# A change to a kernel

A Trainium2 kernel in Tile. Each change is traced through the code before it is run; then its result is given, and at the end why.

## The inputs

From the reference program:

~~~python
D_MODEL = 2048
BATCH = 1
SEQ = 256
DEPTH = 2
DEC_BATCH = 8
DEC_SEQ = 8
PAST_LEN = 2048
PAGE_SIZE = 128
GLA_HEADS = 4
GLA_KEY_DIM = D_MODEL // 2
GLA_VAL_DIM = D_MODEL
GLA_HEAD_K = GLA_KEY_DIM // GLA_HEADS
GLA_HEAD_V = GLA_VAL_DIM // GLA_HEADS
GLA_GATE_RANK = 16
GLA_GATE_TAU = 16.0
GLA_CHUNK = 64
GLA_IN_WIDTH = 2 * GLA_KEY_DIM + 2 * GLA_VAL_DIM + GLA_GATE_RANK
SG_WIDTH = D_MODEL
SG_GROUPS = 8
SG_GROUP_DIM = SG_WIDTH // SG_GROUPS
SG_CHUNK = 128
D_FF = 4 * D_MODEL
N_MIXERS = 2
N_GLA = (DEPTH + 1) // 2
N_SG = DEPTH // 2
DEEPNORM_ALPHA = (2.0 * DEPTH) ** 0.25
DEEPNORM_BETA = (8.0 * DEPTH) ** -0.25
LN_EPS = 1e-5
HEAD_NORM_EPS = 1e-6
kernel_name = "gla_gmlp_hybrid_deepnorm_step"
_drawn_inputs = setup_inputs
def setup_inputs(seed: int = 0) -> dict:
    key = jax.random.key(seed)
    ks = jax.random.split(key, 24)
    nrm = lambda k, shape, s: jax.random.normal(k, shape, jnp.float32) * s
    return {
        "x_prompt": nrm(ks[0], (BATCH, SEQ, D_MODEL), 1.0),
        "x_sample": nrm(ks[1], (DEC_BATCH, DEC_SEQ, D_MODEL), 1.0),
        "state_gla": nrm(ks[2], (N_GLA, DEC_BATCH, GLA_HEADS, GLA_HEAD_K, GLA_HEAD_V), 1.0),
        "gla_w_in": nrm(ks[3], (N_GLA, D_MODEL, GLA_IN_WIDTH), D_MODEL ** -0.5),
        "gla_w_gate": nrm(ks[4], (N_GLA, GLA_GATE_RANK, GLA_KEY_DIM), GLA_GATE_RANK ** -0.5),
        "gla_b_gate": nrm(ks[5], (N_GLA, GLA_KEY_DIM), 0.1),
        "gla_norm_g": 1.0 + nrm(ks[6], (N_GLA, GLA_HEADS, GLA_HEAD_V), 0.02),
        "gla_w_out": nrm(ks[7], (N_GLA, GLA_VAL_DIM, D_MODEL), GLA_VAL_DIM ** -0.5 * DEEPNORM_BETA),
        "sg_w_in": nrm(ks[8], (N_SG, D_MODEL, 2 * SG_WIDTH), D_MODEL ** -0.5),
        "sg_b_in": nrm(ks[9], (N_SG, 2 * SG_WIDTH), 0.02),
        "sg_v_norm_g": 1.0 + nrm(ks[10], (N_SG, SG_WIDTH), 0.02),
        "sg_v_norm_b": nrm(ks[11], (N_SG, SG_WIDTH), 0.02),
        "sg_w_spatial": nrm(ks[12], (N_SG, SG_GROUPS, SG_CHUNK, SG_CHUNK), SG_CHUNK ** -0.5),
        "sg_b_spatial": 1.0 + nrm(ks[13], (N_SG, SG_GROUPS, SG_CHUNK), 0.02),
        "sg_w_out": nrm(ks[14], (N_SG, SG_WIDTH, D_MODEL), SG_WIDTH ** -0.5 * DEEPNORM_BETA),
        "mlp_w1": nrm(ks[15], (DEPTH, D_MODEL, D_FF), D_MODEL ** -0.5),
        "mlp_w2": nrm(ks[16], (DEPTH, D_FF, D_MODEL), D_FF ** -0.5 * DEEPNORM_BETA),
        "ln1_g": 1.0 + nrm(ks[17], (DEPTH, D_MODEL), 0.02),
        "ln1_b": nrm(ks[18], (DEPTH, D_MODEL), 0.02),
        "ln2_g": 1.0 + nrm(ks[19], (DEPTH, D_MODEL), 0.02),
        "ln2_b": nrm(ks[20], (DEPTH, D_MODEL), 0.02),
    }
def setup_inputs(seed=0):
    import zlib
    import numpy as np
    out = dict(_drawn_inputs(seed))
    spreads = {}
    factors = {'gla_norm_g': 22.099, 'sg_v_norm_g': 8.079, 'sg_v_norm_b': 8.262, 'sg_b_spatial': 26.13}
    for name, (base, spread) in spreads.items():
        noise = np.random.default_rng([zlib.crc32(name.encode()), seed]).standard_normal(out[name].shape)
        drawn = base * np.exp(spread * noise) if base else spread * noise
        out[name] = __import__('jax').numpy.asarray(drawn.astype(out[name].dtype))
    for name, factor in factors.items():
        out[name] = (out[name] * factor).astype(out[name].dtype)
    return out
~~~

## The kernel

This version passes the check below.

~~~python
from contextlib import ExitStack
import concourse.bass as bass
import concourse.tile as tile
from concourse import mybir
from concourse._compat import with_exitstack
from concourse.masks import make_identity
F32 = mybir.dt.float32
F32R = mybir.dt.float32r
I32 = mybir.dt.int32
AF = mybir.ActivationFunctionType
ALU = mybir.AluOpType
AX = mybir.AxisListType
P = 128
D = 2048
KT = D // P
TP = 256
DB, DS = 8, 8
T = TP + DB * DS
TW = T + 2
H = 4
DK, DV = 256, 512
CH = 64
NCH = TP // CH
ALPHA = (2.0 * 2) ** 0.25
LN_EPS = 1e-5
HEAD_EPS = 1e-6
TAU = 16.0
UK = 4
UN = 256
NU = KT // UK
V_BG, V_NG = 0, 8
V_L1G, V_L1B, V_L2G, V_L2B = 24, 56, 88, 120
V_SB, V_SG, V_SBB = 152, 184, 200
V_N = 216
class Ring:
    def __init__(self, pool, tag):
        self.pool, self.tag = pool, tag
class Side:
    def __init__(self, steps, units):
        self.steps, self.units = list(steps), units
    def __call__(self):
        n = -(-len(self.steps) // max(self.units, 1))
        self.units -= 1
        for _ in range(n):
            self.steps.pop(0)()
    def flush(self):
        while self.steps:
            self.steps.pop(0)()
@with_exitstack
def step_kernel(ctx: ExitStack, tc: tile.TileContext, A):
    nc = tc.nc
    uid = [0]
    def nm(s):
        uid[0] += 1
        return f"{s}_{uid[0]}"
    cp = ctx.enter_context(tc.tile_pool(name="cp", bufs=1))
    big = ctx.enter_context(tc.tile_pool(name="big", bufs=1))
    wraw = ctx.enter_context(tc.tile_pool(name="wraw", bufs=3))
    wa = ctx.enter_context(tc.tile_pool(name="wa", bufs=4))
    mm = ctx.enter_context(tc.tile_pool(name="mm", bufs=4, space=bass.MemoryType.PSUM))
    gl = ctx.enter_context(tc.tile_pool(name="gl", bufs=4, space=bass.MemoryType.PSUM))
    rings = [Ring(wa, "a")]
    turn = [0]
    def mmtile(n=T):
        return mm.tile([P, n], F32, tag="mm", name=nm("mm"), padded_shape=[P, 512])
    def gltile(n=512):
        return gl.tile([P, n], F32, tag="gl", name=nm("gl"), padded_shape=[P, 512])
    vec = cp.tile([P, V_N], F32, tag="vec", name="vec")
    nc.gpsimd.dma_start(vec[:], A["vec"])
    ident = cp.tile([P, P], F32, tag="ident", name="ident")
    make_identity(nc, ident[:])
    ones = cp.tile([P, P], F32, tag="ones", name="ones")
    nc.vector.memset(ones[:], 1.0)
    eps_l = cp.tile([P, 1], F32, tag="epsl", name="eps_l")
    nc.vector.memset(eps_l[:], LN_EPS)
    eps_h = cp.tile([P, 1], F32, tag="epsh", name="eps_h")
    nc.vector.memset(eps_h[:], HEAD_EPS)
    def col(c):
        return vec[:, c : c + 1]
    def unit(w, row0, q, col0, ring):
        raw = wraw.tile([P, UK, UN], F32, tag="raw", name=nm("raw"))
        r = row0 + q * UK * P
        nc.sync.dma_start(
            raw[:],
            w[r : r + UK * P, col0 : col0 + UN].rearrange("(k p) n -> p k n", p=P),
        )
        hi = ring.pool.tile([P, UK, UN], F32R, tag="h" + ring.tag, name=nm("wh"))
        lo = ring.pool.tile([P, UK, UN], F32R, tag="l" + ring.tag, name=nm("wl"))
        nc.scalar.copy(hi[:], raw[:])
        nc.vector.tensor_sub(lo[:], raw[:], hi[:].bitcast(F32))
        return hi, lo
    def next_ring():
        turn[0] += 1
        return rings[turn[0] % len(rings)]
    def mm3(ps, wh, wl, kk, n, rh, rl, k, c0, cn, first, last):
        s = slice(n * P, (n + 1) * P)
        x_h, x_l = rh[:, k, c0 : c0 + cn], rl[:, k, c0 : c0 + cn]
        nc.tensor.matmul(ps, wl[:, kk, s], x_h, start=first, stop=False)
        nc.tensor.matmul(ps, wh[:, kk, s], x_l, start=False, stop=False)
        nc.tensor.matmul(ps, wh[:, kk, s], x_h, start=False, stop=last)
    def group(w, row0, cols, rh, rl, evict, side=None, width=T, before=None):
        ps = [mmtile(width) for _ in range(2 * len(cols))]
        for q in range(NU):
            if before is not None:
                before(q)
            for i, c in enumerate(cols):
                wh, wl = unit(w, row0, q, c, next_ring())
                for n in range(2):
                    for kk in range(UK):
                        k = q * UK + kk
                        mm3(ps[2 * i + n][:], wh, wl, kk, n, rh, rl, k, 0, width, k == 0, k == KT - 1)
                if side is not None:
                    side()
        for n in range(2 * len(cols)):
            evict(n, ps[n])
    def rsqrt(out, src, scale, eps, eps_t, pool):
        w = pool.tile([P, T], F32, tag="nw", name=nm("nw"), bufs=1)
        y = pool.tile([P, T], F32, tag="ny", name=nm("ny"), bufs=1)
        nc.scalar.activation(y[:], src, AF.Abs_reciprocal_sqrt, bias=eps_t[:], scale=scale)
        nc.vector.tensor_scalar(w[:], src, -0.5 * scale, -0.5 * eps, op0=ALU.mult, op1=ALU.add)
        nc.vector.tensor_mul(w[:], w[:], y[:])
        nc.vector.tensor_mul(w[:], w[:], y[:])
        nc.vector.scalar_tensor_tensor(out, w[:], 1.5, y[:], op0=ALU.add, op1=ALU.mult)
    lp = l2 = z = None
    w_in = A["gla_w_in"]
    C_Q, C_K, C_V, C_R, C_G = 0, H * DK, 2 * H * DK, 2 * H * DK + H * DV, 2 * H * DK + 2 * H * DV
    def bigtile(tag, dt, name):
        return (lp if tag == "b1" else big).tile([P, KT, TW], dt, tag=tag, name=nm(name))
    def parts(pair, name):
        return bigtile(pair + "0", F32R, name + "h"), bigtile(pair + "1", F32R, name + "l")
    xh, xl = parts("a", "x")
    o_all = bigtile("b0", F32, "o_all")
    gst = ExitStack()
    gp = gst.enter_context(tc.tile_pool(name="gp", bufs=1))
    g2 = gst.enter_context(tc.tile_pool(name="g2", bufs=2))
    g3 = gst.enter_context(tc.tile_pool(name="g3", bufs=3))
    xT = A["xT"].rearrange("(k p) t -> p k t", p=P)
    for q in range(8):
        ks = slice(2 * q, 2 * q + 2)
        raw = g3.tile([P, 2, DV], F32, tag="st", name=nm("xr"))
        xr = raw[:, :, 0:T]
        nc.scalar.dma_start(xr, xT[:, ks, :])
        nc.scalar.copy(xh[:, ks, 0:T], xr)
        nc.vector.tensor_sub(xl[:, ks, 0:T], xr, xh[:, ks, 0:T].bitcast(F32))
    wgr = gp.tile([P, KT, 16], F32, tag="wgr", name="wgr")
    nc.gpsimd.dma_start(wgr[:], w_in[:, C_G : C_G + 16].rearrange("(k p) n -> p k n", p=P))
    wg2 = gp.tile([32, H * DK], F32, tag="wg2", name="wg2")
    nc.gpsimd.dma_start(wg2[0:16, :], A["gla_w_gate"])
    nc.gpsimd.dma_start(wg2[16:32, :], A["gla_w_gate"])
    smask = gp.tile([P, T], F32, tag="smask", name="smask")
    nc.vector.memset(smask[:], 1.0)
    nc.vector.memset(smask[:, 0:TP:CH], 0.0)
    nc.vector.memset(smask[:, TP:T:DS], 0.0)
    W0, W1 = TP, TP - P
    mf = gp.tile([P, W0 + W1], F32, tag="mf", name="mf")
    nc.gpsimd.memset(mf[:], 1.0)
    for c0, w in ((0, W0), (W0, W1)):
        nc.gpsimd.affine_select(out=mf[:, c0 : c0 + w], in_=mf[:, c0 : c0 + w], compare_op=ALU.is_ge, fill=0.0,
                                base=0, pattern=[[1, w]], channel_multiplier=-1)
    mask_p = gp.tile([P, W0 + W1], I32, tag="maskp", name="mask_p")
    nc.vector.tensor_copy(mask_p[:], mf[:])
    ms2 = []
    for c in range(2):
        m = gp.tile([P, 4, DS], F32, tag=f"ms{c}", name=f"ms{c}")
        nc.gpsimd.memset(m[:], 1.0)
        nc.gpsimd.affine_select(out=m[:], in_=m[:], compare_op=ALU.is_ge, fill=0.0, base=-DS * c,
                                pattern=[[-32, 4], [0, DS]], channel_multiplier=1)
        nc.gpsimd.affine_select(out=m[:], in_=m[:], compare_op=ALU.is_ge, fill=0.0, base=DS * c,
                                pattern=[[32, 4], [1, DS]], channel_multiplier=-1)
        ms2.append(m)
    nc.vector.tensor_add(ms2[0][:], ms2[0][:], ms2[1][:])
    mask_s = gp.tile([P, 4, DS], I32, tag="masks", name="mask_s")
    nc.vector.tensor_copy(mask_s[:], ms2[0][:])
    scp = gp.tile([P, W0 + W1], F32, tag="scp", name="scp")
    nc.vector.memset(scp[:], 0.0)
    scs = gp.tile([P, 2, 32], F32, tag="scs", name="scs")
    nc.vector.memset(scs[:], 0.0)
    scst = gp.tile([P, 2, P], F32R, tag="scst", name="scst")
    nc.vector.memset(scst[:].bitcast(F32), 0.0)
    QW = P + DS
    qm = gp.tile([P, 2, DB * QW], F32R, tag="qm", name="qm")
    nc.vector.memset(qm[:].bitcast(F32), 0.0)
    fac = gp.tile([P, 2, 9], F32, tag="fac", name="fac")
    nc.vector.memset(fac[:], 1.0)
    glow = gp.tile([32, T], F32, tag="glow", name="glow")
    def low_gate():
        wgp = []
        for i in range(2):
            t = g3.tile([P, 2, DV], F32R, tag="st", name=nm("wgp"))
            v = t[:].rearrange("p a (b c) -> p (a b) c", c=P)
            nc.vector.memset(t[:].bitcast(F32), 0.0)
            ks = slice(8 * i, 8 * i + 8)
            nc.scalar.copy(v[:, :, 0:16], wgr[:, ks, :])
            nc.vector.tensor_sub(v[:, :, 16:32], wgr[:, ks, :], v[:, :, 0:16].bitcast(F32))
            wgp.append(v)
        ps = gltile(T)
        for k in range(KT):
            lhs = wgp[k // 8][:, k % 8, :]
            nc.tensor.matmul(ps[:], lhs, xl[:, k, 0:T], start=(k == 0), stop=False)
            nc.tensor.matmul(ps[:], lhs, xh[:, k, 0:T], start=False, stop=(k == KT - 1))
        nc.scalar.copy(glow[:], ps[0:32, :])
    S0 = A["state"]
    SO = A["o_state_s"]
    def bc4(ap):
        return ap.rearrange("p (b o t) -> p b o t", b=DB, o=1)
    def chunks(ap):
        return ap.rearrange("p (n w) -> p n w", w=CH)
    class Head:
        def __init__(hd, h):
            hd.h = h
            hd.eb, hd.ei, hd.ee = {}, {}, {}
        def tiles(hd):
            hd.qd = gp.tile([P, 2, T], F32, tag="qd", name=nm("qd"))
            hd.qx = gp.tile([P, 2, 5 * CH], F32, tag="qx", name=nm("qx"))
            hd.kip = gp.tile([P, 2, TP], F32, tag="kip", name=nm("kip"))
            hd.kte = gp.tile([P, 2, T], F32, tag="kte", name=nm("kte"))
            hd.kis = gp.tile([P, 2, DB, 4, DS], F32, tag="kis", name=nm("kis"))
            hd.ktp = gp.tile([P, 2, DK], F32, tag="ktp", name=nm("ktp"))
            hd.kts = gp.tile([P, 2, DK], F32R, tag="kts", name=nm("kts"))
            hd.vtp = gp.tile([P, 2, DV], F32, tag="vtp", name=nm("vtp"))
            hd.vts = gp.tile([P, 2, DV], F32R, tag="vts", name=nm("vts"))
        def gate(hd, kt):
            if kt == 0:
                hd.dec = g2.tile([P, 2, NCH + DB], F32, tag="dec", name=nm("dec"))
            f = 2 * hd.h + kt
            ps = gltile(T)
            nc.tensor.matmul(ps[:], wg2[:, f * P : (f + 1) * P], glow[:], start=True, stop=True)
            g = gp.tile([P, T], F32, tag="g", name=nm("g"))
            mn = gp.tile([P, T], F32, tag="mn", name=nm("mn"))
            nc.scalar.activation(g[:], ps[:], AF.Abs, bias=col(V_BG + f))
            nc.vector.tensor_scalar(mn[:], ps[:], col(V_BG + f), 0.0, op0=ALU.add, op1=ALU.min)
            nc.scalar.activation(g[:], g[:], AF.Exp, scale=-1.0)
            nc.scalar.activation(g[:], g[:], AF.Ln, bias=1.0)
            nc.vector.tensor_sub(mn[:], mn[:], g[:])
            b = gp.tile([P, T], F32, tag="b", name=nm("b"))
            nc.vector.tensor_tensor_scan(b[:], smask[:], mn[:], 0.0, op0=ALU.mult, op1=ALU.add)
            eb = g2.tile([P, T], F32, tag="eb", name=nm("eb"))
            ei = g2.tile([P, T], F32, tag="ei", name=nm("ei"))
            ee = g2.tile([P, T], F32, tag="ee", name=nm("ee"))
            for c0, n, w in ((0, NCH, CH), (TP, DB, DS)):
                v = b[:, c0 : c0 + n * w].rearrange("p (n w) -> p n w", w=w)
                nc.vector.tensor_sub(
                    ee[:, c0 : c0 + n * w].rearrange("p (n w) -> p n w", w=w),
                    v[:, :, w - 1 : w].to_broadcast([P, n, w]),
                    v,
                )
            nc.scalar.activation(eb[:], b[:], AF.Exp, scale=1.0 / TAU)
            nc.scalar.activation(ei[:], b[:], AF.Exp, scale=-1.0 / TAU)
            nc.scalar.activation(ee[:], ee[:], AF.Exp, scale=1.0 / TAU)
            nc.vector.tensor_copy(hd.dec[:, kt, 0:NCH], eb[:, CH - 1 : TP : CH])
            nc.vector.tensor_copy(hd.dec[:, kt, NCH:], eb[:, TP + DS - 1 : T : DS])
            hd.eb[kt] = eb
            hd.ei[kt] = ei
            hd.ee[kt] = ee
        def factors(hd):
            d1, d2, d3 = (hd.dec[:, :, c : c + 1] for c in (1, 2, 3))
            nc.vector.tensor_copy(fac[:, :, 1:2], d1)
            nc.vector.tensor_mul(fac[:, :, 2:3], d1, d2)
            nc.vector.tensor_copy(fac[:, :, 4:5], d2)
            nc.vector.tensor_copy(fac[:, :, 7:8], d3)
            nc.vector.tensor_mul(fac[:, :, 6:7], d2, d3)
            nc.vector.tensor_mul(fac[:, :, 5:6], fac[:, :, 2:3], d3)
        def ev_k(hd, kt, ps):
            ei, ee = hd.ei[kt], hd.ee[kt]
            kte = hd.kte[:, kt, :]
            nc.vector.tensor_mul(kte, ps[:], ee[:])
            nc.vector.tensor_mul(hd.kip[:, kt, :], ps[:, 0:TP], ei[:, 0:TP])
            nc.vector.tensor_mul(
                hd.kis[:, kt],
                bc4(ps[:, TP:T]).to_broadcast([P, DB, 4, DS]),
                bc4(ei[:, TP:T]).to_broadcast([P, DB, 4, DS]),
            )
            kend = gp.tile([P, TP], F32, tag="kend", name=nm("kend"))
            nc.vector.tensor_mul(chunks(kend[:]), chunks(kte[:, 0:TP]),
                                 fac[:, kt, 5:9].unsqueeze(2).to_broadcast([P, NCH, CH]))
            kst = g2.tile([P, DB, 4, DS], F32, tag="kst", name=nm("kst"))
            two = [P, DB, 2, DS]
            hi = kst[:, :, 0:2, :]
            nc.scalar.copy(hi.bitcast(F32R), bc4(kte[:, TP:T]).to_broadcast(two))
            nc.vector.tensor_sub(kst[:, :, 2:4, :], bc4(kte[:, TP:T]).to_broadcast(two), hi)
            pt = gltile()
            ks = kst[:].rearrange("p b c t -> p (b c t)")
            for blk in range(2):
                nc.tensor.transpose(pt[:, blk * P : (blk + 1) * P], kend[:, blk * P : (blk + 1) * P], ident[:])
            for g in range(2):
                nc.tensor.transpose(pt[:, TP + g * P : TP + (g + 1) * P], ks[:, g * P : (g + 1) * P], ident[:])
            cs = slice(kt * P, (kt + 1) * P)
            nc.scalar.copy(hd.ktp[:, :, cs], pt[:, 0:TP].rearrange("p (b f) -> p b f", f=P))
            nc.vector.tensor_copy(hd.kts[:, :, cs], pt[:, TP:].rearrange("p (b f) -> p b f", f=P))
        def ev_q(hd, kt, ps):
            qd = hd.qd[:, kt, :]
            nc.vector.scalar_tensor_tensor(qd, ps[:], DK ** -0.5, hd.eb[kt][:], op0=ALU.mult, op1=ALU.mult)
            qx = chunks(hd.qx[:, kt, :])
            for c0, n in ((0, 3), (3, 2)):
                nc.vector.tensor_mul(qx[:, c0 : c0 + n, :], chunks(qd[:, (NCH - n) * CH : TP]),
                                     fac[:, kt, c0 : c0 + n].unsqueeze(2).to_broadcast([P, n, CH]))
            qs = qd[:, TP:T].rearrange("p (b t) -> p b t", t=DS)
            qv = qm[:, kt, :].rearrange("p (b w) -> p b w", w=QW)
            nc.scalar.copy(qv[:, :, 0:DS], qs)
            nc.vector.tensor_sub(qv[:, :, DB * DS : DB * DS + DS], qs, qv[:, :, 0:DS].bitcast(F32))
        def ev_v(hd, vt, ps):
            vfm = g2.tile([P, TP], F32, tag="vfm", name=nm("vfm"))
            nc.scalar.copy(vfm[:], ps[:, 0:TP])
            vst = g2.tile([P, DB, 4, DS], F32, tag="vst", name=nm("vst"))
            two = [P, DB, 2, DS]
            hi = vst[:, :, 0::2, :]
            nc.scalar.copy(hi.bitcast(F32R), bc4(ps[:, TP:T]).to_broadcast(two))
            nc.vector.tensor_sub(vst[:, :, 1::2, :], bc4(ps[:, TP:T]).to_broadcast(two), hi)
            pt = gltile()
            vs = vst[:].rearrange("p b c t -> p (b c t)")
            for blk in range(2):
                nc.tensor.transpose(pt[:, blk * P : (blk + 1) * P], vfm[:, blk * P : (blk + 1) * P], ident[:])
            for g in range(2):
                nc.tensor.transpose(pt[:, TP + g * P : TP + (g + 1) * P], vs[:, g * P : (g + 1) * P], ident[:])
            cs = slice(vt * P, (vt + 1) * P)
            nc.scalar.copy(hd.vtp[:, :, cs], pt[:, 0:TP].rearrange("p (b f) -> p b f", f=P))
            nc.vector.tensor_copy(hd.vts[:, :, cs], pt[:, TP:].rearrange("p (b f) -> p b f", f=P))
        def project_kq(hd, side):
            h = hd.h
            def ev(n, ps):
                if n == 0:
                    side.flush()
                    hd.tiles()
                (hd.ev_k if n < 2 else hd.ev_q)(n % 2, ps)
            group(w_in, 0, (C_K + h * DK, C_Q + h * DK), xh, xl, ev, side)
        def project_v(hd):
            for v0 in (0, 2):
                group(w_in, 0, (C_V + hd.h * DV + v0 * P,), xh, xl, lambda n, ps, v0=v0: hd.ev_v(v0 + n, ps))
        def project_r(hd, side):
            hd.sr = []
            def ev(n, ps):
                sr = g2.tile([P, T], F32, tag="sr", name=nm("sr"), bufs=4)
                nc.scalar.activation(sr[:], ps[:], AF.Silu)
                hd.sr.append(sr)
            for v0 in (0, 2):
                group(w_in, 0, (C_R + hd.h * DV + v0 * P,), xh, xl, ev, side)
        def finish(hd):
            for n in range(4):
                f = 4 * hd.h + n
                o = o_all[:, f, 0:T]
                nc.vector.scalar_tensor_tensor(o, o, col(V_NG + f), hd.rs[:], op0=ALU.mult, op1=ALU.mult)
                nc.vector.tensor_mul(o, o, hd.sr[n][:])
        def prompt_scores(hd):
            pc = gltile(W0 + W1)
            for kt in range(2):
                for c in range(NCH):
                    rows = slice((c % 2) * CH, (c % 2 + 1) * CH)
                    d0 = c * CH if c < 2 else W0 + (c - 2) * CH
                    nc.tensor.matmul(pc[rows, d0 : d0 + CH], hd.kip[:, kt, c * CH : (c + 1) * CH],
                                     hd.qd[:, kt, c * CH : (c + 1) * CH], start=(kt == 0 and c < 2),
                                     stop=(kt == 1 and c == NCH - 1))
                    if c < NCH - 1:
                        w = (NCH - 1 - c) * CH
                        rhs = hd.qd[:, kt, TP - CH : TP] if c == 2 else hd.qx[:, kt, 3 * CH * c : 3 * CH * c + w]
                        nc.tensor.matmul(pc[rows, d0 + CH : d0 + CH + w], hd.kte[:, kt, c * CH : (c + 1) * CH], rhs,
                                         start=False, stop=(kt == 1 and c == 2))
            for r0, a, b in ((0, 0, W0 + W1), (CH, CH, W0), (CH, W0 + CH, W0 + W1)):
                rows = slice(r0, r0 + CH)
                nc.vector.copy_predicated(scp[rows, a:b], mask_p[rows, a:b], pc[rows, a:b])
        def prompt_o(hd, i):
            h = hd.h
            if i == 0:
                hd.s1 = gp.tile([P, T], F32, tag="s1", name=nm("s1"))
            s1 = hd.s1
            po = gltile()
            pv = po[:].rearrange("p (v t) -> p v t", t=TP)
            for v in range(2):
                vs = slice((2 * i + v) * P, (2 * i + v + 1) * P)
                nc.tensor.matmul(pv[:, v, :], hd.vtp[:, 0, vs], scp[:, 0:W0], start=(v == 0), stop=False)
                nc.tensor.matmul(pv[:, v, P:TP], hd.vtp[:, 1, vs], scp[:, W0:], start=False, stop=(v == 1))
            nc.scalar.copy(o_all[:, 4 * h + 2 * i : 4 * h + 2 * i + 2, 0:TP], pv)
            sq = gp.tile([P, 2, TP], F32, tag="sq", name=nm("sq"))
            nc.scalar.activation(sq[:], pv, AF.Square)
            if i == 0:
                nc.vector.tensor_add(s1[:, 0:TP], sq[:, 0, :], sq[:, 1, :])
            else:
                for v in range(2):
                    nc.vector.tensor_add(s1[:, 0:TP], s1[:, 0:TP], sq[:, v, :])
        def prompt_state(hd):
            h = hd.h
            S = g3.tile([P, 2, DV], F32, tag="st", name=nm("S"))
            for kt in range(2):
                pu = gltile()
                for blk in range(2):
                    nc.tensor.matmul(pu[:], hd.ktp[:, blk, kt * P : (kt + 1) * P], hd.vtp[:, blk, :],
                                     start=(blk == 0), stop=(blk == 1))
                nc.scalar.copy(S[:, kt, :], pu[:])
            nc.gpsimd.dma_start(A["o_state_p"][h].rearrange("(k p) v -> p k v", p=P), S[:])
        def sample_scores(hd):
            for g in range(2):
                pc = gltile(32)
                for kt in range(2):
                    ki = hd.kis[:, kt].rearrange("p b c t -> p (b c t)")
                    nc.tensor.matmul(pc[:], ki[:, g * P : (g + 1) * P],
                                     hd.qd[:, kt, TP + 32 * g : TP + 32 * (g + 1)], start=(kt == 0), stop=(kt == 1))
                nc.vector.copy_predicated(scs[:, g, :], mask_s[:].rearrange("p a b -> p (a b)"), pc[:])
                hi = scst[:, g, 32 * g : 32 * (g + 1)]
                nc.scalar.copy(hi, scs[:, g, :])
                nc.vector.tensor_sub(scst[:, g, 64 + 32 * g : 64 + 32 * (g + 1)], scs[:, g, :], hi.bitcast(F32))
        def load(hd, b):
            hd.st[b] = g3.tile([P, 2, DV], F32, tag="st", name=nm("st"))
            nc.gpsimd.dma_start(hd.st[b][:], S0[b, hd.h].rearrange("(k p) v -> p k v", p=P))
        def sample_first(hd):
            hd.st = {}
            hd.load(0)
            hd.load(1)
            hd.po = gltile()
            for g in range(2):
                nc.tensor.matmul(hd.po[:], scst[:, g, :], hd.vts[:, g, :], start=(g == 0), stop=False)
        def sample_step(hd, b, kt):
            g, i = b // 4, b % 4
            if kt == 0 and b + 2 < DB:
                hd.load(b + 2)
            st, po = hd.st[b], hd.po
            sth = g2.tile([P, DV], F32R, tag="sth", name=nm("sth"))
            stl = g2.tile([P, DV], F32R, tag="stl", name=nm("stl"))
            nc.scalar.copy(sth[:], st[:, kt, :])
            nc.vector.tensor_sub(stl[:], st[:, kt, :], sth[:].bitcast(F32))
            for part in (stl, sth):
                nc.tensor.matmul(po[:], qm[:, kt, b * P : (b + 1) * P], part[:], start=False,
                                 stop=(b == DB - 1 and kt == 1 and part is sth))
            pu = gltile()
            nc.tensor.matmul(pu[:], hd.kts[32 * i : 32 * (i + 1), g, kt * P : (kt + 1) * P],
                             hd.vts[32 * i : 32 * (i + 1), g, :], start=True, stop=True)
            nc.vector.scalar_tensor_tensor(st[:, kt, :], st[:, kt, :], hd.dec[:, kt, NCH + b : NCH + b + 1],
                                           pu[:], op0=ALU.mult, op1=ALU.add)
            if kt == 1:
                nc.gpsimd.dma_start(SO[b, hd.h].rearrange("(k p) v -> p k v", p=P), st[:])
        def sample_o(hd):
            h, s1 = hd.h, hd.s1
            os_ = gp.tile([P, DV], F32, tag="os", name=nm("os"))
            nc.scalar.copy(os_[:], hd.po[:])
            pt = gltile()
            for vt in range(4):
                nc.tensor.transpose(pt[:, vt * P : (vt + 1) * P], os_[:, vt * P : (vt + 1) * P], ident[:])
            pv = pt[:].rearrange("p (v c t) -> p v c t", v=4, c=2)
            o_s = o_all[:, 4 * h : 4 * h + 4, TP:T]
            nc.scalar.copy(o_s, pv[:, :, 0, :])
            nc.vector.tensor_add(o_s, o_s, pv[:, :, 1, :])
            sq = gp.tile([P, 4, DB * DS], F32, tag="sqs", name=nm("sq"))
            nc.scalar.activation(sq[:], o_s, AF.Square)
            nc.vector.tensor_reduce(s1[:, TP:T], sq[:].rearrange("p v t -> p t v"), axis=AX.X, op=ALU.add)
            pr = gltile(T)
            nc.tensor.matmul(pr[:], ones[:], s1[:], start=True, stop=True)
            hd.rs = gp.tile([P, T], F32, tag="rs", name=nm("rs"))
            rsqrt(hd.rs[:], pr[:], 1.0 / DV, HEAD_EPS, eps_h, gp)
        def steps(hd):
            yield hd.sample_scores
            yield hd.sample_first
            sample = [lambda b=b, kt=kt: hd.sample_step(b, kt) for b in range(DB) for kt in range(2)]
            prompt = [hd.prompt_scores, lambda: hd.prompt_o(0), lambda: hd.prompt_o(1), hd.prompt_state]
            for i, p in enumerate(prompt):
                yield p
                yield from sample[2 * i : 2 * i + 2]
            yield from sample[2 * len(prompt) :]
            yield hd.sample_o
            yield hd.finish
    hds = [Head(h) for h in range(H)]
    for h, hd in enumerate(hds):
        def gates(hd=hd):
            return [lambda: hd.gate(0), lambda: hd.gate(1), hd.factors]
        hd.project_kq(Side(gates() + side.steps if h else [low_gate] + gates(), 2 * NU))
        hd.project_v()
        side = Side(hd.steps(), 2 * NU + (2 * NU if h < H - 1 else 2 * (NU - 1)))
        hd.project_r(side)
    oh, ol = parts("a", "o")
    def split_o(ks):
        for k in ks:
            nc.scalar.copy(oh[:, k, 0:T], o_all[:, k, 0:T])
            nc.vector.tensor_sub(ol[:, k, 0:T], o_all[:, k, 0:T], oh[:, k, 0:T].bitcast(F32))
    def second_half():
        nonlocal lp, l2, z
        side.flush()
        split_o(range(4 * (H - 1), 4 * H))
        gst.close()
        lp = ctx.enter_context(tc.tile_pool(name="lp", bufs=1))
        l2 = ctx.enter_context(tc.tile_pool(name="l2", bufs=2))
        wb = ctx.enter_context(tc.tile_pool(name="wb", bufs=4))
        rings.append(Ring(wb, "b"))
        z = lp.tile([P, KT, T], F32, tag="z", name="z")
        for q in range(2):
            nc.gpsimd.dma_start(z[:, 8 * q : 8 * q + 8, :], xT[:, 8 * q : 8 * q + 8, :])
    class Norm:
        def __init__(self, src, vg, vb, raw=None):
            self.src, self.vg, self.vb = src, vg, vb
            self.A = lp.tile([P, T], F32, tag="stA", name=nm("stA"))
            self.Q = lp.tile([P, T], F32, tag="stQ", name=nm("stQ"))
            self.c = lp.tile([P, T], F32, tag="stc", name=nm("stc"))
            self.raw = None
            if raw is not None:
                self.raw = gh, gl_ = parts(raw, "dg")
                for j, v in enumerate((vg, vb)):
                    one = slice(T + j, T + j + 1)
                    full = vec[:, v : v + KT].unsqueeze(2)
                    nc.scalar.copy(gh[:, :, one], full)
                    nc.vector.tensor_sub(gl_[:, :, one], full, gh[:, :, one].bitcast(F32))
        def square(self, j):
            s = l2.tile([P, T], F32, tag="s", name=nm("s"))
            nc.scalar.activation(s[:], self.src[:, j, 0:T], AF.Square)
            return s
        def take(self, j):
            A_, Q_, d = self.A[:], self.Q[:], self.src[:, j, 0:T]
            if j == 0:
                nc.scalar.copy(A_, d)
                nc.scalar.activation(Q_, d, AF.Square)
            elif j < KT - 1:
                s = self.square(j)
                nc.vector.tensor_add(A_, A_, d)
                nc.vector.tensor_add(Q_, Q_, s[:])
            if j == KT - 2:
                self.pA, self.pQ = gltile(T), gltile(T)
                nc.tensor.matmul(self.pA[:], ones[:], A_, start=True, stop=False)
                nc.tensor.matmul(self.pQ[:], ones[:], Q_, start=True, stop=False)
            if j == KT - 1:
                s = self.square(j)
                nc.tensor.matmul(self.pA[:], ones[:], d, start=False, stop=True)
                nc.tensor.matmul(self.pQ[:], ones[:], s[:], start=False, stop=True)
            if self.raw is not None:
                gh, gl_ = self.raw[0][:, j, 0:T], self.raw[1][:, j, 0:T]
                nc.scalar.activation(gh, d, AF.Identity, scale=col(self.vg + j))
                nc.vector.scalar_tensor_tensor(gl_, d, col(self.vg + j), gh.bitcast(F32),
                                               op0=ALU.mult, op1=ALU.subtract)
        def add(self, j):
            h_ = KT // 2
            if j == 0:
                return
            if j == 1:
                nc.vector.tensor_add(self.A[:], self.src[:, 0, 0:T], self.src[:, 1, 0:T])
            elif j < h_:
                nc.vector.tensor_add(self.A[:], self.A[:], self.src[:, j, 0:T])
            else:
                self.take(j)
            if j == h_ - 1:
                p = gltile(T)
                nc.tensor.matmul(p[:], ones[:], self.A[:], start=True, stop=True)
                nc.scalar.activation(self.c[:], p[:], AF.Copy, scale=1.0 / (h_ * P))
                for i in range(h_):
                    nc.vector.tensor_sub(self.src[:, i, 0:T], self.src[:, i, 0:T], self.c[:])
                    self.take(i)
        def close(self):
            m2 = l2.tile([P, T], F32, tag="m2", name=nm("m2"), bufs=1)
            self.nd = lp.tile([P, T], F32, tag="nd", name=nm("nd"))
            self.rstd = lp.tile([P, T], F32, tag="rstd", name=nm("rstd"))
            nc.scalar.activation(m2[:], self.pA[:], AF.Square, scale=1.0 / D)
            nc.scalar.activation(self.nd[:], self.pA[:], AF.Copy, scale=-1.0 / D)
            nc.vector.scalar_tensor_tensor(m2[:], self.pQ[:], 1.0 / D, m2[:], op0=ALU.mult, op1=ALU.subtract)
            rsqrt(self.rstd[:], m2[:], 1.0, LN_EPS, eps_l, l2)
        def apply(self, j, yh=None, yl=None):
            y = self.src[:, j, 0:T]
            t = l2.tile([P, T], F32, tag="t", name=nm("t"), bufs=3)
            nc.vector.tensor_add(t[:], self.nd[:], y)
            nc.vector.scalar_tensor_tensor(t[:], t[:], col(self.vg + j), self.rstd[:], op0=ALU.mult, op1=ALU.mult)
            if yh is not None:
                nc.scalar.activation(yh[:, j, 0:T], t[:], AF.Identity, bias=col(self.vb + j))
            nc.scalar.activation(y, t[:], AF.Identity, bias=col(self.vb + j))
            if yh is not None:
                nc.vector.tensor_sub(yl[:, j, 0:T], y, yh[:, j, 0:T].bitcast(F32))
        def correct(self, ps):
            wgb = l2.tile([P, 2], F32, tag="wgb", name=nm("wgb"), bufs=4)
            nc.scalar.copy(wgb[:], ps[:, T:TW])
            t = l2.tile([P, T], F32, tag="t", name=nm("t"), bufs=3)
            nc.vector.scalar_tensor_tensor(t[:], self.nd[:], wgb[:, 0:1], ps[:, 0:T], op0=ALU.mult, op1=ALU.add)
            nc.vector.tensor_mul(t[:], t[:], self.rstd[:])
            return t, wgb[:, 1:2]
    def gemm(w, row0, col0, rh, rl, evict, quad=False, side=None, before=None):
        i = 0
        while i < D // UN:
            n2 = 2 if quad and i == 0 else 1
            group(w, row0, [col0 + (i + m) * UN for m in range(n2)], rh, rl,
                  lambda n, ps, i=i: evict(2 * i + n, ps), side, before=before if i == 0 else None)
            i += n2
    def gemm_of(norm, out, w, col0, evict_raw, evict):
        yh, yl = parts(out, "y")
        norm.close()
        side = Side([lambda j=j: norm.apply(j, yh, yl) for j in range(KT)], 2 * NU)
        group(w, 0, (col0, col0 + UN), *norm.raw, evict_raw, side, width=TW)
        for i in range(2, D // UN):
            group(w, 0, (col0 + i * UN,), yh, yl, lambda n, ps, i=i: evict(2 * i + n, ps))
        return yh, yl
    def residual_gemm(w, rh, rl, row0, scale, vg, vb, raw, quad=False, side=None, before=None):
        norm = None
        def evict(j, ps):
            nonlocal norm
            if j == 0:
                norm = Norm(z, vg, vb, raw)
            zj = z[:, j, :]
            if j < KT // 2:
                nc.vector.scalar_tensor_tensor(zj, zj, scale, ps[:], op0=ALU.mult, op1=ALU.add)
            else:
                nc.vector.tensor_add(zj, zj, ps[:])
            norm.add(j)
            if j == KT // 2 - 1:
                for i in range(KT // 2, KT):
                    zi = z[:, i, :]
                    nc.vector.scalar_tensor_tensor(zi, zi, scale, norm.c[:], op0=ALU.mult, op1=ALU.subtract)
        gemm(w, row0, 0, rh, rl, evict, quad, side, before)
        return norm
    def mlp(i, norm, y_in, h_in, vg, vb, raw):
        w1, w2 = A["mlp_w1"][i], A["mlp_w2"][i]
        NC_ = 4
        for c in range(NC_):
            hs = []
            def sq_relu(j, x, r):
                if not hs:
                    hs.extend(parts(h_in, "h"))
                hh, hl = hs
                f = l2.tile([P, T], F32, tag="f", name=nm("f"))
                nc.vector.scalar_tensor_tensor(f[:], x, 0.0, r[:], op0=ALU.max, op1=ALU.mult)
                nc.scalar.copy(hh[:, j, 0:T], f[:])
                nc.vector.tensor_sub(hl[:, j, 0:T], f[:], hh[:, j, 0:T].bitcast(F32))
            def evict(j, ps):
                r = l2.tile([P, T], F32, tag="r", name=nm("r"))
                nc.scalar.activation(r[:], ps[:], AF.Relu)
                sq_relu(j, ps[:], r)
            def evict_raw(j, ps):
                t, wb_ = norm.correct(ps)
                r = l2.tile([P, T], F32, tag="r", name=nm("r"))
                nc.scalar.activation(r[:], t[:], AF.Relu, bias=wb_)
                sq_relu(j, r[:], r)
            if c == 0:
                yh, yl = gemm_of(norm, y_in, w1, 0, evict_raw, evict)
            else:
                gemm(w1, 0, c * D, yh, yl, evict)
            if c < NC_ - 1:
                def evz(j, ps, s=ALPHA if c == 0 else 1.0):
                    nc.vector.scalar_tensor_tensor(z[:, j, :], z[:, j, :], s, ps[:], op0=ALU.mult, op1=ALU.add)
                gemm(w2, c * D, 0, *hs, evz)
            else:
                return residual_gemm(w2, *hs, c * D, 1.0, vg, vb, raw)
    split_o(range(4 * (H - 1)))
    def before(q):
        if q == NU - 1:
            second_half()
    norm = residual_gemm(A["gla_w_out"], oh, ol, 0, ALPHA, V_L1G, V_L1B, "b", quad=True,
                         side=side, before=before)
    norm = mlp(0, norm, "a", "b", V_L2G, V_L2B, "a")
    nv = v = wsT = bb = wss = u_st = None
    def spatial():
        nonlocal wsT, bb, wss, u_st
        bsp = bigtile("a1", F32, "bsp")
        bs = bsp[:].rearrange("p k t -> p (k t)")
        wsT = bs[:, 0 : 8 * P].rearrange("p (g t) -> p g t", g=8)
        bb = bs[:, 8 * P : 16 * P].rearrange("p (g t) -> p g t", g=8)
        wss = bs[:, 16 * P : 20 * P].rearrange("p (g t) -> p g t", g=8)
        u_st = bs[:, 20 * P : 20 * P + 8 * T].rearrange("p (g t) -> p g t", g=8)
        nc.gpsimd.dma_start(wsT, A["sg_wT"])
        nc.gpsimd.affine_select(out=wsT, in_=wsT, compare_op=ALU.is_ge, fill=0.0, base=0,
                                pattern=[[0, 8], [1, P]], channel_multiplier=-1)
        nc.gpsimd.dma_start(bb, A["sg_bs"].partition_broadcast(P))
        nc.vector.memset(wss[0:64], 0.0)
        for b in range(DB):
            nc.gpsimd.dma_start(wss[DS * b : DS * (b + 1), :, DS * b : DS * (b + 1)], A["sg_wT"][0:DS, :, 0:DS])
        nc.gpsimd.affine_select(out=wss[0:64], in_=wss[0:64], compare_op=ALU.is_ge, fill=0.0, base=0,
                                pattern=[[0, 8], [1, 64]], channel_multiplier=-1)
    def put_v(j, x, bias):
        nonlocal v, nv
        if j == 0:
            v = bigtile("a0", F32, "v")
            nv = Norm(v, V_SG, V_SBB)
        vj = v[:, j, 0:T]
        nc.scalar.activation(vj, x, AF.Gelu, bias=bias)
        if j >= KT // 2:
            nc.vector.tensor_sub(vj, vj, nv.c[:])
        nv.add(j)
        if j == 3:
            spatial()
    def ev_v_raw(j, ps):
        t, wb_ = norm.correct(ps)
        bias = l2.tile([P, 1], F32, tag="bias", name=nm("bias"))
        nc.vector.tensor_add(bias[:], wb_, col(V_SB + KT + j))
        put_v(j, t[:], bias[:])
    yh, yl = gemm_of(norm, "b", A["sg_w_in"], D, ev_v_raw, lambda j, ps: put_v(j, ps[:], col(V_SB + KT + j)))
    nv.close()
    oV = A["o_vT"].rearrange("(k p) t -> p k t", p=P)
    def mix(j):
        g = j // 2
        pt = gltile(T + 64)
        for blk in range(2):
            nc.tensor.transpose(pt[:, blk * P : (blk + 1) * P], v[:, j, blk * P : (blk + 1) * P], ident[:])
        nc.tensor.transpose(pt[0:64, TP : TP + P], v[:, j, TP:T], ident[:])
        vt = l2.tile([P, 2, P], F32, tag="vt", name=nm("vt"))
        vs = l2.tile([64, P], F32, tag="vs", name=nm("vs"))
        nc.scalar.copy(vt[:], pt[:, 0:TP].rearrange("p (b f) -> p b f", f=P))
        nc.scalar.copy(vs[:], pt[0:64, TP : TP + P])
        pm = gltile(T)
        for blk in range(2):
            nc.tensor.matmul(pm[:, blk * P : (blk + 1) * P], vt[:, blk, :], wsT[:, g, :], start=True, stop=True)
        nc.tensor.matmul(pm[:, TP:T], vs[:], wss[0:64, g, :], start=True, stop=True)
        return pm, g
    def mixed(j, pm, g):
        for blk in range(2):
            nc.vector.tensor_add(v[:, j, blk * P : (blk + 1) * P], pm[:, blk * P : (blk + 1) * P], bb[:, g, :])
        nc.vector.tensor_add(
            v[:, j, TP:T].rearrange("p (b t) -> p b t", t=DS),
            pm[:, TP:T].rearrange("p (b t) -> p b t", t=DS),
            bb[:, g : g + 1, 0:DS].to_broadcast([P, DB, DS]),
        )
    def mix4(j0):
        for j in range(j0, j0 + 4):
            nv.apply(j)
        nc.gpsimd.dma_start(oV[:, j0 : j0 + 4, :], v[:, j0 : j0 + 4, TP:T])
    def ev_u(j, ps):
        u = u_st[:, j % 8, :]
        nc.scalar.activation(u, ps[:], AF.Gelu, bias=col(V_SB + j))
        nc.vector.tensor_mul(v[:, j, 0:T], v[:, j, 0:T], u)
    steps = []
    for j in range(KT):
        if j % 4 == 0:
            steps.append(lambda j=j: mix4(j))
        steps.append(lambda j=j: mixed(j, *mix(j)))
    side = Side(steps, 6 * NU)
    gemm(A["sg_w_in"], 0, 0, yh, yl, ev_u, side=side)
    ph, pl = parts("b", "p")
    for k in range(KT):
        nc.scalar.copy(ph[:, k, 0:T], v[:, k, 0:T])
        nc.vector.tensor_sub(pl[:, k, 0:T], v[:, k, 0:T], ph[:, k, 0:T].bitcast(F32))
    norm = residual_gemm(A["sg_w_out"], ph, pl, 0, ALPHA, V_L1G + KT, V_L1B + KT, "a", quad=True)
    norm = mlp(1, norm, "b", "a", V_L2G + KT, V_L2B + KT, None)
    norm.close()
    for j in range(KT):
        norm.apply(j)
        if j % 2 == 1:
            nc.sync.dma_start(A["o_yT"].rearrange("(k p) t -> p k t", p=P)[:, j - 1 : j + 1, :],
                              z[:, j - 1 : j + 1, :])
def kernel(**inputs):
    import numpy as np
    import concourse.bacc as _bacc
    import concourse.tile as _tile
    from concourse.bass_utils import run_bass_kernel_spmd as _run
    I = {k: np.asarray(v) for k, v in inputs.items()}
    def cols(*vs):
        return np.concatenate([v.reshape(-1, P) for v in vs], axis=0)
    vec = cols(I["gla_b_gate"][0], I["gla_norm_g"][0], I["ln1_g"], I["ln1_b"], I["ln2_g"], I["ln2_b"],
               I["sg_b_in"][0], I["sg_v_norm_g"][0], I["sg_v_norm_b"][0])
    x = np.concatenate([I["x_prompt"].reshape(TP, D), I["x_sample"].reshape(DB * DS, D)], axis=0)
    arrays = {
        "vec": vec.T,
        "xT": x.T,
        "state": I["state_gla"][0],
        "gla_w_in": I["gla_w_in"][0],
        "gla_w_gate": I["gla_w_gate"][0],
        "gla_w_out": I["gla_w_out"][0],
        "sg_w_in": I["sg_w_in"][0],
        "sg_wT": I["sg_w_spatial"][0].transpose(2, 0, 1),
        "sg_bs": I["sg_b_spatial"][0],
        "sg_w_out": I["sg_w_out"][0],
        "mlp_w1": I["mlp_w1"],
        "mlp_w2": I["mlp_w2"],
    }
    arrays = {k: np.ascontiguousarray(a) for k, a in arrays.items()}
    outs = {
        "o_yT": (D, T),
        "o_state_p": (H, DK, DV),
        "o_state_s": (DB, H, DK, DV),
        "o_vT": (D, DB * DS),
    }
    nc = _bacc.Bacc("TRN2", target_bir_lowering=False, num_devices=1)
    A = {k: nc.dram_tensor(k, a.shape, F32, kind="ExternalInput").ap() for k, a in arrays.items()}
    A.update({k: nc.dram_tensor(k, s, F32, kind="ExternalOutput").ap() for k, s in outs.items()})
    with _tile.TileContext(nc) as tc:
        step_kernel(tc, A)
    r = _run(nc, [arrays], core_ids=[0]).results[0]
    y = np.asarray(r["o_yT"]).T
    return (
        np.ascontiguousarray(y[:TP]).reshape(1, TP, D),
        np.ascontiguousarray(y[TP:]).reshape(DB, DS, D),
        np.asarray(r["o_state_p"]).reshape(1, 1, H, DK, DV),
        np.asarray(r["o_state_s"]).reshape(1, DB, H, DK, DV),
        np.ascontiguousarray(np.asarray(r["o_vT"]).T).reshape(1, DB, DS, D),
    )
~~~

## The check

Each version is built for the chip and then run in the instruction-level simulator with its race detector on. The run must end, and the outputs must be finite and agree with the reference within bounds. A version can fail by a data race, a semaphore race, a deadlock, NaN or inf, wrong values, a read of memory that it has not written, or a refusal by the build. The simulator fills memory that was never written with NaN and refuses most reads of bytes that still belong to an earlier tile. Tile gives a tile its slot at its first write; tiles of one tag take their slots in the order in which the code first writes them, while other ready work may be reordered; a deadlock over slots is found when the kernel is built.

## Change 1, to the kernel above

~~~diff
--- before.py
+++ after.py
@@ -133,17 +133,17 @@
     gst = ExitStack()
     gp = gst.enter_context(tc.tile_pool(name="gp", bufs=1))
     g2 = gst.enter_context(tc.tile_pool(name="g2", bufs=2))
-    g3 = gst.enter_context(tc.tile_pool(name="g3", bufs=3))
+    g3 = gst.enter_context(tc.tile_pool(name="g3", bufs=4))
     xT = A["xT"].rearrange("(k p) t -> p k t", p=P)
-    for q in range(8):
-        ks = slice(2 * q, 2 * q + 2)
-        raw = g3.tile([P, 2, DV], F32, tag="st", name=nm("xr"))
-        xr = raw[:, :, 0:T]
-        nc.scalar.dma_start(xr, xT[:, ks, :])
-        nc.scalar.copy(xh[:, ks, 0:T], xr)
-        nc.vector.tensor_sub(xl[:, ks, 0:T], xr, xh[:, ks, 0:T].bitcast(F32))
-    wgr = gp.tile([P, KT, 16], F32, tag="wgr", name="wgr")
-    nc.gpsimd.dma_start(wgr[:], w_in[:, C_G : C_G + 16].rearrange("(k p) n -> p k n", p=P))
+    def load_x(q):
+        for ks in (slice(4 * q, 4 * q + 2), slice(4 * q + 2, 4 * q + 4)):
+            raw = g3.tile([P, 2, DV], F32, tag="st", name=nm("xr"))
+            xr = raw[:, :, 0:T]
+            nc.sync.dma_start(xr, xT[:, ks, :])
+            nc.scalar.copy(xh[:, ks, 0:T], xr)
+            nc.vector.tensor_sub(xl[:, ks, 0:T], xr, xh[:, ks, 0:T].bitcast(F32))
+    wgr = gp.tile([P, 2, TP], F32, tag="sq", name="wgr")[:, 0, :].rearrange("p (k n) -> p k n", n=16)
+    nc.gpsimd.dma_start(wgr, w_in[:, C_G : C_G + 16].rearrange("(k p) n -> p k n", p=P))
     wg2 = gp.tile([32, H * DK], F32, tag="wg2", name="wg2")
     nc.gpsimd.dma_start(wg2[0:16, :], A["gla_w_gate"])
     nc.gpsimd.dma_start(wg2[16:32, :], A["gla_w_gate"])
@@ -152,13 +152,13 @@
     nc.vector.memset(smask[:, 0:TP:CH], 0.0)
     nc.vector.memset(smask[:, TP:T:DS], 0.0)
     W0, W1 = TP, TP - P
-    mf = gp.tile([P, W0 + W1], F32, tag="mf", name="mf")
-    nc.gpsimd.memset(mf[:], 1.0)
+    mf = gp.tile([P, DV], F32, tag="os", name="mf")[:, 0 : W0 + W1]
+    nc.gpsimd.memset(mf, 1.0)
     for c0, w in ((0, W0), (W0, W1)):
         nc.gpsimd.affine_select(out=mf[:, c0 : c0 + w], in_=mf[:, c0 : c0 + w], compare_op=ALU.is_ge, fill=0.0,
                                 base=0, pattern=[[1, w]], channel_multiplier=-1)
     mask_p = gp.tile([P, W0 + W1], I32, tag="maskp", name="mask_p")
-    nc.vector.tensor_copy(mask_p[:], mf[:])
+    nc.vector.tensor_copy(mask_p[:], mf)
     ms2 = []
     for c in range(2):
         m = gp.tile([P, 4, DS], F32, tag=f"ms{c}", name=f"ms{c}")
@@ -172,14 +172,14 @@
     mask_s = gp.tile([P, 4, DS], I32, tag="masks", name="mask_s")
     nc.vector.tensor_copy(mask_s[:], ms2[0][:])
     scp = gp.tile([P, W0 + W1], F32, tag="scp", name="scp")
-    nc.vector.memset(scp[:], 0.0)
+    nc.gpsimd.memset(scp[:], 0.0)
     scs = gp.tile([P, 2, 32], F32, tag="scs", name="scs")
-    nc.vector.memset(scs[:], 0.0)
+    nc.gpsimd.memset(scs[:], 0.0)
     scst = gp.tile([P, 2, P], F32R, tag="scst", name="scst")
-    nc.vector.memset(scst[:].bitcast(F32), 0.0)
+    nc.gpsimd.memset(scst[:].bitcast(F32), 0.0)
     QW = P + DS
     qm = gp.tile([P, 2, DB * QW], F32R, tag="qm", name="qm")
-    nc.vector.memset(qm[:].bitcast(F32), 0.0)
+    nc.gpsimd.memset(qm[:].bitcast(F32), 0.0)
     fac = gp.tile([P, 2, 9], F32, tag="fac", name="fac")
     nc.vector.memset(fac[:], 1.0)
     glow = gp.tile([32, T], F32, tag="glow", name="glow")
@@ -315,14 +315,14 @@
             cs = slice(vt * P, (vt + 1) * P)
             nc.scalar.copy(hd.vtp[:, :, cs], pt[:, 0:TP].rearrange("p (b f) -> p b f", f=P))
             nc.vector.tensor_copy(hd.vts[:, :, cs], pt[:, TP:].rearrange("p (b f) -> p b f", f=P))
-        def project_kq(hd, side):
+        def project_kq(hd, side, before=None):
             h = hd.h
             def ev(n, ps):
                 if n == 0:
                     side.flush()
                     hd.tiles()
                 (hd.ev_k if n < 2 else hd.ev_q)(n % 2, ps)
-            group(w_in, 0, (C_K + h * DK, C_Q + h * DK), xh, xl, ev, side)
+            group(w_in, 0, (C_K + h * DK, C_Q + h * DK), xh, xl, ev, side, before=before)
         def project_v(hd):
             for v0 in (0, 2):
                 group(w_in, 0, (C_V + hd.h * DV + v0 * P,), xh, xl, lambda n, ps, v0=v0: hd.ev_v(v0 + n, ps))
@@ -399,7 +399,7 @@
                 nc.vector.tensor_sub(scst[:, g, 64 + 32 * g : 64 + 32 * (g + 1)], scs[:, g, :], hi.bitcast(F32))
         def load(hd, b):
             hd.st[b] = g3.tile([P, 2, DV], F32, tag="st", name=nm("st"))
-            nc.gpsimd.dma_start(hd.st[b][:], S0[b, hd.h].rearrange("(k p) v -> p k v", p=P))
+            nc.sync.dma_start(hd.st[b][:], S0[b, hd.h].rearrange("(k p) v -> p k v", p=P))
         def sample_first(hd):
             hd.st = {}
             hd.load(0)
@@ -459,7 +459,8 @@
     for h, hd in enumerate(hds):
         def gates(hd=hd):
             return [lambda: hd.gate(0), lambda: hd.gate(1), hd.factors]
-        hd.project_kq(Side(gates() + side.steps if h else [low_gate] + gates(), 2 * NU))
+        hd.project_kq(Side(gates() + side.steps if h else [low_gate] + gates(), 2 * NU),
+                      None if h else load_x)
         hd.project_v()
         side = Side(hd.steps(), 2 * NU + (2 * NU if h < H - 1 else 2 * (NU - 1)))
         hd.project_r(side)
~~~

### Trace

1. The hunks in order.
 - `g3` goes from `bufs=3` to `bufs=4`. Its only tag is "st", with tiles `[P, 2, DV]` of 4096 bytes per partition.
 - The eager loop over 8 pairs of k tiles becomes `load_x(q)`, which fills `xh`/`xl` for k = 4q..4q+3 through two "st" tiles. Its DMAs move from `nc.scalar` to `nc.sync`.
 - `wgr` becomes a view of a tile of tag "sq". `mf` becomes a view of a tile of tag "os".
 - The memsets of `scp`, `scs`, `scst` and `qm` move from VectorE to GpSimd.
 - `project_kq` gains `before` and passes it to `group`.
 - `load` moves its state DMA to `nc.sync`.
 - Head 0 passes `load_x` as `before`; the other heads pass None.

2. Space. In the GLA phase, per partition:
 - cp: 864 + 512 + 512 + 64 (two small tiles padded to 32) = 1952.
 - big: a0, a1, b0 at 16*322*4 = 20608 each, 61824.
 - wraw: 3*4096 = 12288. wa: 8*4096 = 32768. Running total 108832.
 - gp before the change: constants and scratch up to `glow` 22752; `qd` to `vts` 24064; `g`, `mn`, `b` 3840; `kend` 1024; `s1` 1280; `sq` 2048; `os` 2048; `sqs` 1024; `rs` 1280; `nw` and `ny` 2560. Sum 61920.
 - g2: 2*(96 + 3840 + 3072 + 4096) + 4*1280 = 27328.
 - g3 before: 12288. Total before: 210368.
 The change adds 4096 and removes 1024 (`wgr`) and 1536 (`mf`), giving 211904. The Trainium skill's SBUF page gives about 208 KiB usable. It fits with about 900 bytes left.

3. Do the shared tags "sq" and "os" create a slot cycle? The `wgr` view takes 256 floats of row 0, viewed as 16 by 16, exactly k and n. It is written by the gpsimd DMA and last read in `low_gate`. The next tile of tag "sq" is first written in head 0's `prompt_o(0)`, which belongs to `steps`, run during `project_r`. `low_gate` comes earlier in the code and needs nothing from `prompt_o`, so there is no cycle. `mf` is last read by `nc.vector.tensor_copy(mask_p[:], mf)`; the next "os" tile is written in `sample_o`. `mf` spans 384 of 512 columns, all covered by `nc.gpsimd.memset(mf, 1.0)`. Both close.

4. GpSimd memsets. All four targets are SBUF tiles and the values are zero. PSUM is not involved, which is what GpSimd cannot reach. Later writers and readers are on ScalarE, VectorE and TensorE, in `ev_q`, `sample_scores`, `prompt_scores`, `prompt_o`, `sample_first` and `sample_step`; these are accesses to the same named tiles, from which Tile derives the waits. Closed.

5. DMA queues. `load` on `nc.sync` moves F32 to F32 with no cast, accumulate or transpose, so HWDGE is allowed. The destination is `[P, 2, DV]` with partitions in dim 0. The sync queue also carries the weight loads. Could a state load waiting for an "st" slot block weights that the release needs? With four slots, `load(b + 2)` reuses the slot of b - 2. That slot's release needs the two `sample_step` calls of b - 2 and their gpsimd store, all earlier in the code, and the weights those could depend on were issued earlier on the queue. No cycle appears.

6. `load_x` under `group`. `group` runs `for q in range(NU)` with NU = KT // UK = 4, calling `before(q)` first and then two units (cols K and Q).
 - q = 0: slices 0:2 and 2:4 are written; the unit's matmuls use k = 0..3. Covered.
 - q = 2: slices 8:10 and 10:12; k = 8..11. Covered.
 - q = 3: slices 12:14 and 14:16; k = 12..15. Covered.
 The projection itself has each k slice written before use. `project_v` and `project_r` follow the whole group, so they also see all 16.

7. The other reader of `xh`/`xl` during this group is the side work. Where does `low_gate` run? Head 0 builds `Side([low_gate] + gates(), 2 * NU)`: 4 steps, units 8. `group` calls `side()` after each unit. First call: `n = -(-4 // 8)` = 1, units become 7, and `self.steps.pop(0)()` runs step 0, which is `low_gate`. That call follows q = 0, i = 0, when only `load_x(0)` has been traced.

8. What does `low_gate` read there? Its loop is `for k in range(KT)`, with matmuls on `xl[:, k, 0:T]` and then `xh[:, k, 0:T]`.
 - k = 0..3: written by `load_x(0)`.
 - k = 4: the writer is `load_x(1)`, called from `before(1)`, later in the code.
 - k = 8: the writer is `load_x(2)`. k = 15: the writer is `load_x(3)`.
 So 12 of 16 slices of each operand are read before any write.

9. Can the scheduler put the loads ahead of these reads? Dependencies follow tracing order: the matmul on k = 4 is recorded first, so the later `nc.scalar.copy(xh[:, ks, 0:T], xr)` is a write after a read and waits for it. No reordering can supply the data. The slots are not the obstacle either: `xh` and `xl` received their slots at the first write, in `load_x(0)`, and they are the first tiles of tags "a0" and "a1". Nothing else was placed in those bytes, so they have never been written.

10. Consequence. The first matmul on `xl[:, 4, 0:T]` reads memory that no instruction wrote, and the simulator holds NaN there. Zero weights in `wgp` would not mask it. If execution continued, `ps` and `glow` would turn NaN, then `gate(0)` and every decay of every head. The unwritten read comes before any such value. It is ordered rather than racing, so neither race class applies.

11. Remaining places. The "st" ring at that point holds two `load_x(0)` tiles and then two `wgp` tiles, which fill the four slots. `load_x(1)` reuses the first of them once its copy and subtract are done, independent of `low_gate`'s matmuls; nothing deadlocks. The closures of `wgr` index `wgr[:, ks, :]` on the view, with shape `[P, 8, 16]`, as before.

12. Weighing. Space, tags, queues and GpSimd memsets close. One fault is certain on every schedule: `low_gate`, popped by the first `side()`, consumes all 16 k slices when only 4 are loaded. The forecast is a failure at a read of never-written SBUF, in `low_gate` at k = 4. NaN is its downstream sign and the nearest alternative label.

Verdict before the run: it reads memory that it has not written, or goes out of bounds (chance of passing: 2 in 100).

### Result

The version read memory that it had not written, or went out of bounds.

~~~text
RuntimeError: Attempt to read data for sbuf tensor xl_2_87 (id: 12) accessed memory that's uninitialized
~~~

## Trying a fix

Step 8 found this fault: `xl_2_87` is `xl`, first read by `low_gate` beyond `load_x(0)` at k = 4. The four steps of head 0 must follow `load_x(3)`. Leaving them to `side.flush()` at n == 0 supplies that order and keeps the staged loads.

~~~diff
--- before.py
+++ after.py
@@ -323,5 +323,5 @@
                     hd.tiles()
                 (hd.ev_k if n < 2 else hd.ev_q)(n % 2, ps)
-            group(w_in, 0, (C_K + h * DK, C_Q + h * DK), xh, xl, ev, side, before=before)
+            group(w_in, 0, (C_K + h * DK, C_Q + h * DK), xh, xl, ev, side if before is None else None, before=before)
         def project_v(hd):
             for v0 in (0, 2):
~~~

For head 0 no step is popped inside `group`; `ev(0)` flushes `low_gate`, both gates and `factors` after all 16 slices are written and before `ev_k` needs them. No tile is added, so the about 900 spare bytes remain. Four open "mm" banks do not block the steps, which use "gl". The "st" order becomes eight loads, two `wgp` tiles, then states. A hidden fault in the later state loads on the sync queue is the main remaining risk. Chance of passing: 91 in 100.

The patched version passed the check.

The run confirms that leaving head 0's steps to `side.flush()` cures the fault under this check; the patched version was not run on a chip. The staged loads stay, but the patch gives up the interleaving of head 0's gate work with its first projection. `low_gate` could also be popped at the seventh or eighth `side()` call, after `load_x(3)`. The moved memsets and the sync queue were not tested alone.

## Why change 1 failed

The rule comes from the code and the message: a read traced before its only writer gets unwritten bytes, where nothing was placed in those bytes before. Before the change, the eager loop over 8 pairs wrote all 16 slices ahead of `group`, so `low_gate` was safe at any call of `side()`.

By the code a chip would be harmed too: the matmuls would take whatever SBUF held in 12 of the 16 slices, and the gates of every head would be wrong (not run).

The trace in hindsight. Steps 7 and 8 decided it and hold. The message agrees with the `xl` read coming before the `xh` read. The byte totals in step 2 recount to 211904, with about 900 left.

Step 5 is false where it says "`load(b + 2)` reuses the slot of b - 2" for every b. `prompt_state` puts its tile `S` into tag "st" before the steps of b = 3, so `load(5)` comes four tiles after state 2, which is b - 1. That state's steps and store are also earlier in the code, so the finding of no cycle stands. The "st" order given with the fix leaves out `S` as well; it stands between the states 4 and 5 of each head.

The patched version keeps the larger ring, the shared tags, the memsets and the sync queue, and passes, which settles the doubts on them under this check.

To carry over. When an eager load is split into pieces issued inside a loop, list every reader of the loaded tile, side steps included, and count at which call each one runs against how many pieces have been written by then.
